# A change to a kernel

A Trainium2 kernel in raw Bass for eight cores. Each change is traced through the code before it is run; then its result is given, and at the end why.

## The reference

~~~python
import math
import jax, jax.numpy as jnp
from jax import lax
import numpy as np
D_MODEL = 1024
BATCH = 4
SEQ = 4096
DEPTH = 2
D_MIX = D_MODEL
N_MIXERS = 4
D_GROUP = D_MIX // N_MIXERS
HEADS_PER_MIXER = 4
HEAD_DIM = D_GROUP // HEADS_PER_MIXER
CHUNK = 128
CONF_KERNEL = 31
POOL_WINDOWS = (2, 4, 8, 16)
SHORT_KERNEL = 3
N_EXPERTS = 16
N_EXPERT_GROUPS = 4
EXPERTS_PER_GROUP = N_EXPERTS // N_EXPERT_GROUPS
TOP_K = 2
D_EXPERT = 512
D_IN_GMLP = 2 * D_GROUP
D_IN_CONF = 2 * D_GROUP
D_IN_POOL = D_GROUP
D_IN_SCONV = 3 * D_GROUP
D_IN = D_IN_GMLP + D_IN_CONF + D_IN_POOL + D_IN_SCONV
ALPHA = (2 * DEPTH) ** 0.25
BETA = (8 * DEPTH) ** -0.25
LN_EPS = 1e-5
RMS_EPS = 1e-6
kernel_name = "hybrid_gmlp_conformer_pool_shortconv_sharedrouter_moe"
def layer_norm(x, g, b):
    xf = x.astype(jnp.float32)
    mu = jnp.mean(xf, -1, keepdims=True)
    var = jnp.mean(jnp.square(xf - mu), -1, keepdims=True)
    y = (xf - mu) * lax.rsqrt(var + LN_EPS)
    return (y * g.astype(jnp.float32) + b.astype(jnp.float32)).astype(x.dtype)
def group_rms_norm(y, g):
    B_, S_, _ = y.shape
    yf = y.astype(jnp.float32).reshape(B_, S_, N_MIXERS, D_GROUP)
    yf = yf * lax.rsqrt(jnp.mean(jnp.square(yf), -1, keepdims=True) + RMS_EPS)
    return (yf.reshape(B_, S_, D_MIX) * g.astype(jnp.float32)).astype(y.dtype)
def causal_depthwise_conv(x, w):
    K, C = w.shape
    return lax.conv_general_dilated(
        x, w[:, None, :].astype(x.dtype), window_strides=(1,),
        padding=[(K - 1, 0)], dimension_numbers=('NWC', 'WIO', 'NWC'),
        feature_group_count=C)
def spatial_gating_mixer(z, ln_g, ln_b, w_s, b_s):
    u, v = jnp.split(z, 2, axis=-1)
    v = layer_norm(v, ln_g, ln_b)
    B_, S_, _ = v.shape
    v = v.reshape(B_, S_ // CHUNK, CHUNK, HEADS_PER_MIXER, HEAD_DIM)
    mask = jnp.tril(jnp.ones((CHUNK, CHUNK), dtype=bool))
    w = jnp.where(mask, w_s, 0).astype(v.dtype)
    s = jnp.einsum('hts,bnshd->bnthd', w, v) + b_s.T[:, :, None].astype(v.dtype)
    return u * s.reshape(B_, S_, D_GROUP)
def conformer_conv_mixer(z, dw_w, dw_b, ln_g, ln_b, pw):
    a, g = jnp.split(z, 2, axis=-1)
    h = a * jax.nn.sigmoid(g)
    h = causal_depthwise_conv(h, dw_w) + dw_b.astype(h.dtype)
    h = jax.nn.silu(layer_norm(h, ln_g, ln_b))
    return h @ pw
def multiscale_pool_mixer(z, w_grp, scale):
    B_, S_, _ = z.shape
    G = len(POOL_WINDOWS)
    zg = z.astype(jnp.float32).reshape(B_, S_, G, HEAD_DIM)
    csum = jnp.pad(jnp.cumsum(zg, axis=1), ((0, 0), (1, 0), (0, 0), (0, 0)))
    windows = jnp.array(POOL_WINDOWS, dtype=jnp.int32)
    t = jnp.arange(S_, dtype=jnp.int32)[:, None]
    lo_idx = jnp.maximum(t + 1 - windows, 0)
    window_sum = csum[:, 1:] - csum[:, lo_idx, jnp.arange(G)]
    count = jnp.minimum(t + 1, windows).astype(jnp.float32)
    pooled = (window_sum / count[None, :, :, None] - zg).astype(z.dtype)
    y = jnp.einsum('bsgd,gde->bsge', pooled, w_grp).reshape(B_, S_, D_GROUP)
    return y * scale
def short_gated_conv_mixer(z, conv_w):
    b_gate, c_gate, h = jnp.split(z, 3, axis=-1)
    return b_gate * causal_depthwise_conv(c_gate * h, conv_w)
def hybrid_mixer(x, w_in, gm_ln_g, gm_ln_b, gm_w_s, gm_b_s, cf_dw_w, cf_dw_b,
                 cf_ln_g, cf_ln_b, cf_pw, pool_w, pool_scale, sc_w, mix_norm_g, w_o):
    z = x @ w_in
    o1 = D_IN_GMLP
    o2 = o1 + D_IN_CONF
    o3 = o2 + D_IN_POOL
    z_a, z_b, z_c, z_d = z[..., :o1], z[..., o1:o2], z[..., o2:o3], z[..., o3:]
    y = jnp.concatenate([
        spatial_gating_mixer(z_a, gm_ln_g, gm_ln_b, gm_w_s, gm_b_s),
        conformer_conv_mixer(z_b, cf_dw_w, cf_dw_b, cf_ln_g, cf_ln_b, cf_pw),
        multiscale_pool_mixer(z_c, pool_w, pool_scale),
        short_gated_conv_mixer(z_d, sc_w),
    ], axis=-1)
    return group_rms_norm(y, mix_norm_g) @ w_o
def grouped_moe(x, router_w, router_b, w_gate, w_up, w_down):
    B_, S_, D = x.shape
    xt = x.reshape(-1, D)
    logits = (xt @ router_w).astype(jnp.float32)
    sel = logits + router_b.astype(jnp.float32)
    grp = sel.reshape(-1, N_EXPERT_GROUPS, EXPERTS_PER_GROUP)
    grp_score = lax.top_k(grp, TOP_K)[0].sum(-1)
    best = jnp.argmax(grp_score, axis=-1)
    in_group = (jnp.arange(N_EXPERTS) // EXPERTS_PER_GROUP)[None, :] == best[:, None]
    masked = jnp.where(in_group, sel, -jnp.inf)
    _, idx = lax.top_k(masked, TOP_K)
    gates = jax.nn.softmax(jnp.take_along_axis(logits, idx, axis=-1), axis=-1)
    dense_gates = (jax.nn.one_hot(idx, N_EXPERTS, dtype=jnp.float32) * gates[..., None]).sum(1)
    y = jnp.zeros(xt.shape, jnp.float32)
    for e in range(N_EXPERTS):
        h = jax.nn.silu(xt @ w_gate[e]) * (xt @ w_up[e])
        y = y + dense_gates[:, e:e + 1] * (h @ w_down[e]).astype(jnp.float32)
    return y.astype(x.dtype).reshape(B_, S_, D)
def setup_inputs(seed: int = 0) -> dict:
    key = jax.random.key(seed)
    ks = jax.random.split(key, 24)
    L = DEPTH
    def nrm(k, shape, scale):
        return jax.random.normal(k, shape, jnp.float32) * scale
    return {
        "x": nrm(ks[0], (BATCH, SEQ, D_MODEL), 1.0),
        "w_in": nrm(ks[1], (L, D_MODEL, D_IN), D_MODEL ** -0.5),
        "gm_ln_g": 1.0 + nrm(ks[2], (L, D_GROUP), 0.02),
        "gm_ln_b": nrm(ks[3], (L, D_GROUP), 0.02),
        "gm_w_s": nrm(ks[4], (L, HEADS_PER_MIXER, CHUNK, CHUNK), CHUNK ** -0.5),
        "gm_b_s": 1.0 + nrm(ks[5], (L, HEADS_PER_MIXER, CHUNK), 0.02),
        "cf_dw_w": nrm(ks[6], (L, CONF_KERNEL, D_GROUP), CONF_KERNEL ** -0.5),
        "cf_dw_b": nrm(ks[7], (L, D_GROUP), 0.02),
        "cf_ln_g": 1.0 + nrm(ks[8], (L, D_GROUP), 0.02),
        "cf_ln_b": nrm(ks[9], (L, D_GROUP), 0.02),
        "cf_pw": nrm(ks[10], (L, D_GROUP, D_GROUP), D_GROUP ** -0.5),
        "pool_w": nrm(ks[11], (L, len(POOL_WINDOWS), HEAD_DIM, HEAD_DIM), HEAD_DIM ** -0.5),
        "pool_scale": 1.0 + nrm(ks[12], (L, D_GROUP), 0.02),
        "sc_w": nrm(ks[13], (L, SHORT_KERNEL, D_GROUP), SHORT_KERNEL ** -0.5),
        "mix_norm_g": 1.0 + nrm(ks[14], (L, D_MIX), 0.02),
        "w_o": nrm(ks[15], (L, D_MIX, D_MODEL), BETA * D_MIX ** -0.5),
        "ln1_g": 1.0 + nrm(ks[16], (L, D_MODEL), 0.02),
        "ln1_b": nrm(ks[17], (L, D_MODEL), 0.02),
        "router_w": nrm(ks[18], (D_MODEL, N_EXPERTS), D_MODEL ** -0.5),
        "router_b": nrm(ks[19], (N_EXPERTS,), 0.01),
        "exp_w_gate": nrm(ks[20], (L, N_EXPERTS, D_MODEL, D_EXPERT), D_MODEL ** -0.5),
        "exp_w_up": nrm(ks[21], (L, N_EXPERTS, D_MODEL, D_EXPERT), D_MODEL ** -0.5),
        "exp_w_down": nrm(ks[22], (L, N_EXPERTS, D_EXPERT, D_MODEL), BETA * D_EXPERT ** -0.5),
        "ln2_g": 1.0 + nrm(ks[23], (L, D_MODEL), 0.02),
        "ln2_b": nrm(jax.random.fold_in(ks[23], 1), (L, D_MODEL), 0.02),
    }
def reference(x, w_in, gm_ln_g, gm_ln_b, gm_w_s, gm_b_s, cf_dw_w, cf_dw_b, cf_ln_g,
              cf_ln_b, cf_pw, pool_w, pool_scale, sc_w, mix_norm_g, w_o, ln1_g, ln1_b,
              router_w, router_b, exp_w_gate, exp_w_up, exp_w_down, ln2_g, ln2_b):
    for l in range(DEPTH):
        m = hybrid_mixer(x, w_in[l], gm_ln_g[l], gm_ln_b[l], gm_w_s[l], gm_b_s[l],
                         cf_dw_w[l], cf_dw_b[l], cf_ln_g[l], cf_ln_b[l], cf_pw[l],
                         pool_w[l], pool_scale[l], sc_w[l], mix_norm_g[l], w_o[l])
        x = layer_norm(ALPHA * x + m, ln1_g[l], ln1_b[l])
        f = grouped_moe(x, router_w, router_b, exp_w_gate[l], exp_w_up[l], exp_w_down[l])
        x = layer_norm(ALPHA * x + f, ln2_g[l], ln2_b[l])
    return x
~~~

## The kernel

This version passes the check below. Parts that the changes do not touch are left out, as marked.

~~~python
from contextlib import ExitStack
import numpy as np
import concourse.bass as bass
import concourse.mybir as mybir
from concourse.bass_utils import run_bass_kernel_spmd
F32 = mybir.dt.float32
BF16 = mybir.dt.bfloat16
I32 = mybir.dt.int32
ALU = mybir.AluOpType
AF = mybir.ActivationFunctionType
AX = mybir.AxisListType
_DSZ = {F32: 4, BF16: 2, I32: 4}
L = 2
D = 1024
NCORES = 8
SEQ = 4096
TM = 2048
HALO = 128
T = TM + HALO
NT = T // 128
NE = 16
DE = 512
ALPHA = float((2 * L) ** 0.25)
LN_EPS = 1e-5
RMS_EPS = 1e-6
NB = 512
XNB = 512
XBLOCKS = [(0, 128)] + [(128 + i * XNB, XNB) for i in range(TM // XNB)]
MBLOCKS = [(0, 128)] + [(128 + i * NB, NB) for i in range(TM // NB)]
XOFF = []
_o = 0
for (_t0, _nb) in XBLOCKS:
    XOFF.append(_o)
    _o += 8 * _nb
XT_COLS = _o
# ... lines 36 to 41 stand in the diff
PP_CLG = 64
PP_CLB = 66
PP_PSC = 68
PP_SCW = 70
PP_MG = 76
# ... lines 47 to 88 left out
class Dram:
    def __init__(self, ap, name):
        self.ap = ap
        self.name = name
        self.entries = {}
    def rows(self, a, c):
        return Ref(self.ap, self, (0, 1, a, c))
# ... lines 96 to 100 left out
LAT = {"pe": 0.2, "act": 0.06, "dve": 0.06, "pool": 0.1, "sp": 0.05}
# ... lines 102 to 106 left out
def _cost(E, w, r):
    n = max(_free(x) for x in list(w) + list(r)) if E.name != "pe" else _free(w[0])
# ... lines 109 to 116 left out
def _bytes(w, r):
    rf = (list(r) + list(w))[0] if not w else w[0]
    n = 128
    for x in (list(w) + list(r)):
        if isinstance(x.buf, Dram):
            continue
        n = 128 * (x.box[3] - x.box[2])
        if x.ap.dtype == BF16:
            n *= 2
        break
    return n
class Op:
    __slots__ = ("E", "fn", "w", "r", "dma", "cost", "lat", "preds", "succs", "npred", "prio", "ready", "fin", "tab")
    def __init__(self, E, fn, w, r, dma, cost, lat, tab=None):
        self.E, self.fn, self.w, self.r, self.dma, self.cost, self.lat, self.tab = E, fn, w, r, dma, cost, lat, tab
def _link(ops):
# ... lines 133 to 136 left out
    for n, op in enumerate(ops):
        if op.dma is not None:
            members.setdefault(op.dma[0], []).append(n)
            if op.dma[2] == 0:
                for k in members.pop(op.dma[0]):
                    last[k] = n
    for n, op in enumerate(ops):
# ... lines 144 to 152 left out
        if op.dma is not None:
            key = op.dma[0]
# ... lines 155 to 157 left out
        for wf in op.w:
            lst = state.setdefault(id(wf.buf), [])
            lst[:] = [e for e in lst if not _cov(wf.box, e[0])]
            lst.append((wf.box, n, True))
        for rf in op.r:
            state.setdefault(id(rf.buf), []).append((rf.box, n, False))
        for k in list(pre):
# ... lines 165 to 171 stand in the diff
        op.succs = []
    for n, op in enumerate(ops):
        for k in op.preds:
            ops[k].succs.append(n)
        op.npred = len(op.preds)
        op.ready = 0.0
    for n in range(N - 1, -1, -1):
        op = ops[n]
        best = 0.0
        for s in op.succs:
            if ops[s].prio > best:
                best = ops[s].prio
        op.prio = best + op.cost + op.lat + hop
# ... lines 185 to 187 left out
    for n, op in enumerate(ops):
        free.setdefault(op.E.name, 0.0)
        pool.setdefault(op.E.name, [])
        if op.npred == 0:
            pool[op.E.name].append(n)
# ... lines 193 to 197 left out
    while done < N:
        bt, be = None, None
        for e in free:
            if not pool[e]:
                continue
            if e not in first:
                first[e] = min(ops[n].ready for n in pool[e])
# ... lines 205 to 209 left out
        for k in pool[e]:
            o = ops[k]
# ... lines 212 to 219 left out
        op = ops[n]
# ... lines 221 to 226 left out
        if op.dma is not None:
            b = op.dma[1]
# ... lines 229 to 234 left out
        order.append(n)
        done += 1
        for s in op.succs:
            o = ops[s]
            kind = o.preds[n]
# ... lines 240 to 259 left out
class Emitter:
    def __init__(self, nc, sems):
# ... lines 262 to 267 left out
        self.sp = Eng("sp", nc.sync)
# ... lines 269 to 271 left out
        self.rec = None
        self.prog = None
        self.spans = []
        self.plan = []
    def flush(self):
        ops, self.prog = self.prog, None
        order, starts, span = arrange(ops)
        self.spans.append(span)
        self.plan.append([(ops[n], starts[n]) for n in order])
        for n in order:
            o = ops[n]
            if o.dma is not None:
                self._dma(o.E, o.fn, o.dma[0], o.w, o.r, o.dma[2])
# ... lines 285 to 319 left out
    def replay(self, rec):
        rec()
    def op(self, E, fn, w=(), r=(), tab=None):
        if self.rec is not None:
            self.rec.append(lambda: self.op(E, fn, w, r, tab))
            return None
        if self.prog is not None:
            self.prog.append(Op(E, fn, tuple(w), tuple(r), None, _cost(E, w, r), LAT[E.name], tab))
            return None
        self._waits(E, self._collect(E, r, w, False))
        ins = fn(E.e)
        E.ticket += 1
        ins.then_inc(self.sems[E.sem], 1)
# ... lines 333 to 340 stand in the diff
            semkey, w, r, group_left)
    def gather(self, out, in_, idx, semkey, w=(), r=(), group_left=0):
        self._dma(self.pool, lambda e: e.indirect_dma_start(
            out=out, out_offset=None, in_=in_, in_offset=bass.IndirectOffsetOnAxis(ap=idx, axis=0)),
            semkey, w, r, group_left)
    def branch_in(self, tag, bufs):
        engs = [self.pe, self.act, self.dve, self.pool, self.sp]
        saved = [(E.sem, E.ticket, dict(E.seen)) for E in engs], [(b, dict(b.entries)) for b in bufs]
        for E in engs:
# ... lines 350 to 352 left out
    def branch_out(self, tag, saved, dkeys):
        engs = [self.pe, self.act, self.dve, self.pool, self.sp]
        for E in engs:
            for X in engs:
                if X.ticket and E.seen.get(X.sem, 0) < X.ticket:
                    E.e.wait_ge(self.sems[X.sem], X.ticket)
            for k in dkeys:
                if self.dma_count.get(k, 0) and E.seen.get(k, 0) < self.dma_count[k]:
                    E.e.wait_ge(self.sems[k], self.dma_count[k])
        for E, (sk, tk, seen) in zip(engs, saved[0]):
# ... lines 363 to 374 stand in the diff
        ins = start(E.e)
        c = self.dma_count.get(semkey, 0) + 16
        self.dma_count[semkey] = c
        ins.then_inc(self.sems[semkey], 16)
        self._record(r, w, semkey, c + 16 * group_left)
        self.n_inst += 1
        return ins
def build(n_layers=L, stop=None):
    nc = bass.Bass("TRN2", target_bir_lowering=False, dynamic_dma_scratch_size=8192)
    def din(name, shape):
        return nc.dram_tensor(name, list(shape), F32, kind="ExternalInput").ap()
    x_d = din("x", [T, D])
    ident_d = din("ident", [128, 128])
    maskT_d = din("maskT", [128, 128])
    rcfix_d = din("rcfix", [128, 32])
    invw_d = din("invw", [128, 2])
    hflag_d = din("hflag", [128, 1])
    vmask_d = din("vmask", [128, 1])
    rbb_d = din("rbb", [128, NE])
    ebase_d = din("ebase", [128, NE])
    trash_d = din("trash", [128, 2 * NT])
    pp_d = din("pp", [L, 128, NPP])
    bc3_d = din("bc3", [L, 128, 768])
    lnp_d = din("lnp", [L, 128, 4096])
    gmwT_d = din("gmwT", [L, 128, 512])
    pbd_d = din("pbd", [L, 256, 128])
    w_in_d = din("w_in", [L, D, 2048])
# ... lines 402 to 415 stand in the diff
            allbufs.append(bf)
            return bf
        def ps(name, F, dt=F32):
            h = st.enter_context(nc.psum_tensor(name, [128, F], dt))
            bf = Buf(h, name, 128, F, dt)
# ... lines 421 to 429 stand in the diff
                                                  "dwg0", "dwu0", "dwd0", "dwg1", "dwu1", "dwd1")]
        sems = {k: st.enter_context(nc.semaphore(k)) for k in semnames}
        em = Emitter(nc, sems)
        em.prog = []
        PE, ACT, DVE, POOL, SP = em.pe, em.act, em.dve, em.pool, em.sp
        xtok = sb("xtok", NT * D)
        xT = sb("xT", XT_COLS, BF16)
        wbuf = sb("wbuf", 24576, BF16)
# ... lines 438 to 448 left out
        rbb = sb("rbb", NE)
# ... lines 450 to 452 left out
        rwb = sb("rwb", 8 * NE, BF16)
# ... lines 454 to 459 left out
        scrb = sb("scrb", 5632, BF16)
# ... lines 461 to 466 left out
        xbs = [(lambda a=0, c=D, k=k: scrb(1536 + k * D + a, 1536 + k * D + c)) for k in range(4)]
        rb = sb("rb", 10 * 64)
        gov = sb("gov", NT * NE)
        geff = sb("geff", 2 * NT)
        gai = sb("gai", 2 * NT, I32)
        sci = sb("sci", 2 * NT, I32)
        trash = sb("trash", 2 * NT)
        ebase = sb("ebase", NE)
# ... lines 475 to 478 left out
        xgS = [(lambda a, c, k=k: xT(k * CT * D + a, k * CT * D + c)) for k in range(2)]
        xgT = [(lambda a, c, k=k: xT((2 + k) * CT * D + a, (2 + k) * CT * D + c)) for k in range(2)]
        ybs = [View(xT, 4 * CT * D + k * 2 * D, F32, D) for k in range(2)] + [View(yT, k * 2 * D, F32, D) for k in range(2)]
        ygs = [(lambda a=0, c=D, k=k: scr(k * D + a, k * D + c)) for k in range(4)] + ybs[2:]
# ... lines 483 to 503 left out
        def ts(E, out, a, s1, op0, s2=None, op1=None):
# ... lines 505 to 527 left out
        def xloc(t0):
            if t0 < 128:
                return 0, t0
            return 1 + (t0 - 128) // XNB, (t0 - 128) % XNB
        def xT_tok(t0, n, kc):
            xb_, c0 = xloc(t0)
            nbx = XBLOCKS[xb_][1]
            assert c0 + n <= nbx
            return xT(XOFF[xb_] + kc * nbx + c0, XOFF[xb_] + kc * nbx + c0 + n)
        def xtile(i, f0=0, f1=D):
            return xtok(i * D + f0, i * D + f1)
        def pipeline(items, stages):
            n, m = len(items), len(stages)
            for step in range(n + m - 1):
                for k in range(m - 1, -1, -1):
                    idx = step - k
                    if 0 <= idx < n:
                        stages[k](idx, items[idx])
        def SMT(i, a, c):
            return sm(i * 17 + a, i * 17 + c)
        def ln_stages(goff, ring0=0):
            def sA(r, i):
                for c in range(2):
                    em.op(DVE, lambda e, c=c: e.bn_stats(out=SMT(i, c * 6, c * 6 + 6).ap, in_=xtile(i, c * 512, (c + 1) * 512).ap),
                          w=[SMT(i, c * 6, c * 6 + 6)], r=[xtile(i, c * 512, (c + 1) * 512)])
# ... lines 553 to 558 left out
            def sC(r, i):
                act(xtile(i), xtile(i), AF.Identity, bias=SMT(i, 16, 17), scale=SMT(i, 15, 16))
            def sD(r, i):
                tt(POOL, xtile(i), xtile(i), lnp(goff, goff + D), ALU.mult)
                tt(POOL, xtile(i), xtile(i), lnp(goff + D, goff + 2 * D), ALU.add)
            return [sA, sB, sC, sD]
        def xT_stages(scale0=None, alpha_after=False, pt_fixed=None):
            def sE(r, i):
                xb = xbs[r % 4]
                if scale0 is not None and i == 0:
                    act(xb(), xtile(i), AF.Identity, scale=scale0)
                elif alpha_after:
                    act(xb(), xtile(i), AF.Identity, scale=1.0 / ALPHA)
                else:
                    cpy(ACT, xb(), xtile(i))
            def sF(r, i):
                xb = xbs[r % 4]
                pT = pTs[r % 2 if pt_fixed is None else pt_fixed]
                for kc in range(8):
                    em.op(PE, lambda e, kc=kc: e.transpose(out=pT(kc * 128, (kc + 1) * 128).ap, in_=xb(kc * 128, (kc + 1) * 128).ap,
                                                    identity=identb().ap),
                          w=[pT(kc * 128, (kc + 1) * 128)], r=[xb(kc * 128, (kc + 1) * 128), identb()])
            def sG(r, i):
                pT = pTs[r % 2 if pt_fixed is None else pt_fixed]
                b, c0 = xloc(i * 128)
                nb = XBLOCKS[b][1]
                dst = xT(XOFF[b], XOFF[b] + 8 * nb).v(
                    lambda ap: ap.rearrange("p (k t) -> p k t", k=8)[:, :, c0:c0 + 128])
                src = pT().v(lambda ap: ap.rearrange("p (k t) -> p k t", k=8))
                cpy(ACT, dst, src)
            return [sE, sF, sG]
        def rms_group(yf, nb, gcol, c0):
            sq = S(TM0 + 2, 0, nb)
            for j in range(2):
                act(sq, yf[j], AF.Square)
                mm(B[4](0, nb), ones(), sq, j == 0, j == 1)
            ve = S(TM0 + 1, 0, nb)
            ts(DVE, ve, B[4](0, nb), 1.0 / 256.0, ALU.mult, RMS_EPS, ALU.add)
# ... lines 597 to 608 stand in the diff
        em.op(DVE, lambda e: e.memset(ones().ap, 1.0), w=[ones()])
# ... lines 610 to 623 stand in the diff
                       w=[wbuf(16384 + q * 4096, 16384 + (q + 1) * 4096)], group_left=1 - q)
        def load_layer_params(l):
            lst = [(SP, ppb(), pp_d[l]), (SP, bc3(), bc3_d[l]), (SP, lnp(), lnp_d[l, :, 0:2048]), (SP, wmS(), gmwT_d[l])]
            n = len(lst)
            for k, (E, rf, d) in enumerate(lst):
                em.dma(E, rf.ap, d, "dpar", w=[rf], group_left=n - 1 - k)
            em.dma(POOL, pwb().ap.rearrange("p (k n) -> p k n", k=2),
                   cf_pw_d[l].rearrange("(k p) n -> p k n", p=128), "dparp", w=[pwb()], group_left=1)
            em.dma(POOL, pbd().ap.rearrange("p (k n) -> p k n", k=2),
                   pbd_d[l].rearrange("(k p) n -> p k n", p=128), "dparp", w=[pbd()], group_left=0)
            ts(DVE, lnp(), lnp(), ALPHA, ALU.mult)
# ... lines 635 to 654 stand in the diff
        dgi = [0]
        pre_e0 = [False]
        def zbank():
            b = B[2 + zrot[0] % 2]
            zrot[0] += 1
            return b
        def zmm(bank, t0, nb, col0):
            for kc in range(8):
                mm(bank(0, nb), win(kc, col0, col0 + 128), xT_tok(t0, nb, kc), kc == 0, kc == 7)
        def finish_dump():
            for i in range(1, NT):
                em.dma(SP, out_d[(i - 1) * 128:i * 128, :], xtile(i).ap, "dout", r=[xtile(i)])
            SP.e.wait_ge(sems["dout"], em.dma_count["dout"])
# ... lines 668 to 671 left out
        for l in range(n_layers):
# ... lines 673 to 677 left out
            def G_section(b):
                t0, nb = MBLOCKS[b]
                tiles = list(range(t0 // 128, (t0 + nb) // 128))
                state_only = last and b == 0 and stop is None
                GS = 292
                def g_bufs(r):
# ... lines 684 to 689 left out
                    vb = lambda a, c: scrb(1024 + a, 1024 + c)
                    return pUV, pS_, sl, u_sb, vn, yg, q, vb, pTs[1]
                def g0(r, i):
                    pUV = g_bufs(r)[0]
                    for kc in range(8):
                        mm(pUV(), xT_tok(i * 128, 128, kc), win(kc, 0, 512), kc == 0, kc == 7)
# ... lines 696 to 736 left out
                def g9(r, i):
                    pT = g_bufs(r)[8]
                    c0 = i * 128 - t0
# ... lines 740 to 744 left out
            def CPS_section(b):
                t0, nb = MBLOCKS[b]
# ... lines 747 to 884 left out
            def O0_section(b):
                t0, nb = MBLOCKS[b]
                tiles = list(range(t0 // 128, (t0 + nb) // 128))
                for r, i in enumerate(tiles):
                    c0 = i * 128 - t0
# ... lines 890 to 896 left out
            def A_section(b):
                t0, nb = MBLOCKS[b]
                tiles = list(range(t0 // 128, (t0 + nb) // 128))
                pipeline(tiles, ln_stages(0) + xT_stages(alpha_after=True, pt_fixed=0))
            def R_section(b):
                t0, nb = MBLOCKS[b]
# ... lines 903 to 954 left out
                for t in range(nt):
                    if t == 0:
                        cpy(DVE, ac(0, NE), cum)
                    else:
                        tt(DVE, ac(t * NE, (t + 1) * NE), ac((t - 1) * NE, t * NE), mka((t - 1) * NE, t * NE), ALU.add)
                tt(DVE, cum, ac(n - NE, n), mka(n - NE, n), ALU.add)
# ... lines 961 to 989 left out
                tt(DVE, gov(i0 * NE, (i0 + nt) * NE), eq1, eq2, ALU.add)
                for t in range(nt):
                    for k in range(2):
                        c = k * NT + i0 + t
                        m = c
                        em.scatter(xgD.ap, sci(c, c + 1).ap, xbs[t]().ap, "dsc", w=[xgD.rows(m, m + 1)],
                                   r=[xbs[t](), sci(c, c + 1)], group_left=2 * nt - 1 - (2 * t + k))
                if b == len(MBLOCKS) - 1:
                    mm(col(128, NE), onesb(), cum, True, True)
                    rmax(m1.v(lambda ap: ap[:, 0:1]), col(128, NE), NE)
                    ts(DVE, flag(), m1.v(lambda ap: ap[:, 0:1]), float(CAP), ALU.is_gt)
            def recorded(fn, *a):
                em.rec = []
                fn(*a)
                r_, em.rec = em.rec, None
                return r_
            def interleave(ra, rb):
                na, nb_ = len(ra), len(rb)
                out, ia, ib = [], 0, 0
                while ia < na or ib < nb_:
                    if ib >= nb_ or (ia < na and ia * nb_ <= ib * na):
                        out.append(ra[ia]); ia += 1
                    else:
                        out.append(rb[ib]); ib += 1
                return out
            nblk = len(MBLOCKS)
            skip0 = last and stop is None
            if skip0:
                CPS_section(0)
            fb = 1 if skip0 else 0
            G_section(fb)
            CPS_section(fb)
            O0_section(fb)
# ... lines 1023 to 1028 stand in the diff
                        em.replay(rec)
                    O0_section(b + 1)
                    pass
                else:
                    for rec in ra:
                        em.replay(rec)
# ... lines 1035 to 1037 left out
            em.dma(SP, lnp().ap, lnp_d[l, :, 2048:4096], "dln2", w=[lnp()])
            load_expert(l, 0)
            load_expert(l, 1)
            yg = ygD[l]
            def x_load(e):
                s = e % 2
                em.dma(SP, xgS[s](0, CT * D).ap.rearrange("p (j d) -> p j d", j=CT),
                       xgD.ap[e * CAP:(e + 1) * CAP, :].rearrange("(j p) d -> p j d", p=128), "dxg%d" % s,
                       w=[xgS[s](0, CT * D)], r=[xgD.rows(0, 1000)])
            def x_turn(e, j):
                s = e % 2
                pT = pTs[j % 2]
                for kc in range(8):
                    src = xgS[s](j * D + kc * 128, j * D + (kc + 1) * 128)
                    dst = pT(kc * 128, (kc + 1) * 128)
                    em.op(PE, lambda e_, src=src, dst=dst: e_.transpose(out=dst.ap, in_=src.ap, identity=identb().ap),
                          w=[dst], r=[src, identb()])
                dst = xgT[s](0, CT * D).v(
# ... lines 1056 to 1062 left out
            for e_ in range(NE):
                s = e_ % 2
                base = s * 12288
                hb0 = s * 4 * CAP
                for fc in range(4):
                    pG = B[(fc % 2) * 2]
                    pU = B[(fc % 2) * 2 + 1]
                    for (pX, w0) in ((pG, base), (pU, base + 4096)):
                        for kc in range(8):
                            mm(pX(0, CAP), wbuf(w0 + kc * 512 + fc * 128, w0 + kc * 512 + (fc + 1) * 128),
                               xgT[s](kc * CAP, (kc + 1) * CAP), kc == 0, kc == 7)
                    sg = SG(fc % 2, CAP)
                    act(sg, pG(0, CAP), AF.Silu)
                    tt(DVE, scrb(hb0 + fc * CAP, hb0 + (fc + 1) * CAP), sg, pU(0, CAP), ALU.mult)
                    if e_ + 1 < NE and fc >= 1:
                        x_turn(e_ + 1, fc - 1)
                if e_ + 2 < NE:
                    x_load(e_ + 2)
                for j in range(CT):
                    yb = ybs[yi % 4]
                    for nh in range(2):
                        pY = B[4 + nh]
                        for fc in range(4):
                            mm(pY(), scrb(hb0 + fc * CAP + j * 128, hb0 + fc * CAP + (j + 1) * 128),
                               wbuf(base + 8192 + fc * 1024 + nh * 512, base + 8192 + fc * 1024 + (nh + 1) * 512),
                               fc == 0, fc == 3)
                        cpy(DVE, yb(nh * 512, (nh + 1) * 512), pY())
                    r0 = e_ * CAP + j * 128
                    em.dma(SP, yg.ap[r0:r0 + 128, :], yb().ap, "dy%d" % (yi % 4), w=[yg.rows(r0, r0 + 128)], r=[yb()])
                    yi += 1
                if e_ + 2 < NE:
                    load_expert(l, e_ + 2)
            em.flush()
            for E in (PE, ACT, DVE, POOL, SP):
# ... lines 1097 to 1100 left out
            with nc.If(over != 0):
                saved = em.branch_in(tag, allbufs)
                tl = list(range(1 if last else 0, NT))
                pipeline(tl, xT_stages(alpha_after=True))
# ... lines 1105 to 1107 left out
                for e_ in range(NE):
                    base = (e_ % 2) * 12288
                    for b, (t0, nb) in enumerate(XBLOCKS):
# ... lines 1111 to 1113 left out
                        for fc in range(4):
                            pG = B[(fc % 2) * 2]
                            pU = B[(fc % 2) * 2 + 1]
                            for (pX, w0) in ((pG, base), (pU, base + 4096)):
                                for kc in range(8):
                                    mm(pX(0, nb), wbuf(w0 + kc * 512 + fc * 128, w0 + kc * 512 + (fc + 1) * 128),
                                       xT_tok(t0, nb, kc), kc == 0, kc == 7)
                            sg = SG(fc % 2, nb)
                            act(sg, pG(0, nb), AF.Silu)
                            tt(DVE, scrb(hb0 + fc * nb, hb0 + (fc + 1) * nb), sg, pU(0, nb), ALU.mult)
                        for i in range(t0 // 128, (t0 + nb) // 128):
                            c0 = i * 128 - t0
                            for nh in range(2):
                                pY = B[4 + nh]
                                for fc in range(4):
                                    mm(pY(), scrb(hb0 + fc * nb + c0, hb0 + fc * nb + c0 + 128),
                                       wbuf(base + 8192 + fc * 1024 + nh * 512, base + 8192 + fc * 1024 + (nh + 1) * 512),
                                       fc == 0, fc == 3)
                                stt(DVE, xtile(i, nh * 512, (nh + 1) * 512), pY(), gov(i * NE + e_, i * NE + e_ + 1),
                                    xtile(i, nh * 512, (nh + 1) * 512), ALU.mult, ALU.add)
                        it += 1
                    if e_ + 2 < NE:
                        load_expert(l, e_ + 2, tag)
                em.branch_out(tag, saved, ["dw%s%d%s" % (k, s_, tag) for k in "gud" for s_ in range(2)])
            nc.end_ifs()
            em.prog = []
            if not last:
                load_layer_weights(l + 1)
            def c_gather(r, i):
                for k in range(2):
                    q = (r % 3) * 2 + k
                    c = k * NT + i
                    em.gather(ygs[q]().ap, yg.ap, gai(c, c + 1).ap, "dg%d" % q, w=[ygs[q]()],
                              r=[yg.rows(0, NSLOT), gai(c, c + 1)])
            def c_add(r, i):
                for k in range(2):
                    q = (r % 3) * 2 + k
                    c = k * NT + i
                    stt(DVE, xtile(i), ygs[q](), geff(c, c + 1), xtile(i), ALU.mult, ALU.add)
            def c_out(r, i):
                em.dma(SP, out_d[(i - 1) * 128:i * 128, :], xtile(i).ap, "dout", r=[xtile(i)])
            def c_scale(r, i):
                tt(POOL, xtile(i), xtile(i), lnp(0, D), ALU.mult)
                tt(DVE, xtile(i), xtile(i), lnp(D, 2 * D), ALU.add)
            stages = [c_gather, lambda r, i: None, c_add] + ln_stages(0)[:3] + [c_scale]
            if last:
                pipeline(list(range(1, NT)), stages + [c_out])
# ... lines 1161 to 1166 stand in the diff
        build.em = em
    return nc
_CACHE = {}
def _host_consts(half):
    ident = np.eye(128, dtype=np.float32)
    s = np.arange(128)
    maskT = (s[:, None] <= s[None, :]).astype(np.float32)
    wins = np.array([2, 4, 8, 16])
    p = np.arange(128)
    rcfix = np.zeros((128, 32), np.float32)
    invw = np.zeros((128, 2), np.float32)
    for j in range(2):
        w = wins[2 * j + (p // 64)].astype(np.float32)
        invw[:, j] = 1.0 / w
        t = np.arange(16, dtype=np.float32)[None, :]
        if half == 0:
            rcfix[:, j * 16:(j + 1) * 16] = 1.0 / np.minimum(t + 1.0, w[:, None])
        else:
            rcfix[:, j * 16:(j + 1) * 16] = 1.0 / w[:, None]
    hflag = np.full((128, 1), float(half), np.float32)
    vmask = hflag * (p[:, None] >= HALO - 32).astype(np.float32)
    return ident, maskT, rcfix, invw, hflag, vmask
def kernel(x, w_in, gm_ln_g, gm_ln_b, gm_w_s, gm_b_s, cf_dw_w, cf_dw_b, cf_ln_g, cf_ln_b, cf_pw, pool_w,
           pool_scale, sc_w, mix_norm_g, w_o, ln1_g, ln1_b, router_w, router_b, exp_w_gate, exp_w_up,
           exp_w_down, ln2_g, ln2_b):
    f = lambda a: np.ascontiguousarray(np.asarray(a, dtype=np.float32))
    x = f(x)
    pp = np.zeros((L, 128, NPP), np.float32)
    bc3 = np.zeros((L, 128, 768), np.float32)
    lnp = np.zeros((L, 128, 4096), np.float32)
    gmwT = np.zeros((L, 128, 512), np.float32)
    pbd = np.zeros((L, 256, 128), np.float32)
# ... lines 1199 to 1201 left out
    for l in range(L):
# ... lines 1203 to 1221 left out
            gmwT[l, :, h * 128:(h + 1) * 128] = gm_w_s[l, h].T
        for g in range(4):
            c, q = g // 2, g % 2
            pbd[l, c * 128 + q * 64:c * 128 + (q + 1) * 64, q * 64:(q + 1) * 64] = pool_w[l, g]
    ebase = np.zeros((128, NE), np.float32) + (np.arange(NE) * CAP)[None, :].astype(np.float32)
# ... lines 1227 to 1236 stand in the diff
        bi, half = c // 2, c % 2
        xc = np.zeros((T, D), np.float32)
        xc[HALO:] = x[bi, half * TM:(half + 1) * TM]
        if half == 1:
            xc[:HALO] = x[bi, TM - HALO:TM]
# ... lines 1242 to 1244 left out
        in_maps.append(m)
    if "nc" not in _CACHE:
        _CACHE["nc"] = build()
    res = run_bass_kernel_spmd(_CACHE["nc"], in_maps, core_ids=list(range(NCORES)))
    out = np.zeros((4, SEQ, D), np.float32)
# ... lines 1250 to 1253 left out
~~~

## The check

Each version is built for the chip and then run in the instruction-level simulator with its race detector on. The run must end, and the outputs must be finite and agree with the reference within bounds. A version can fail by a data race, a semaphore race, a deadlock, NaN or inf, wrong values, a read of memory that it has not written, or a refusal by the build. The simulator fills memory that was never written with NaN and refuses most reads of bytes that still belong to an earlier tile. The race detector takes semaphore waits and drains, with what follows from them, as order. Queue order serves between TensorE's matmuls and transposes, except in the row-tile case below; on another engine it does not order a compute instruction's write after an earlier compute instruction's read, whatever the distance. It also counts as data races, when nothing orders them, two engines on one PSUM bank and 32-partition quadrant, reads included; two matmuls from different row tiles of one tiling mode into one bank and quadrant; and two Pool instructions in which different Q7 cores both read or both write the same 16 partitions, the cores being counted from each operand's start partition. A wait on an engine's compute instruction covers its earlier compute instructions. Most reads of SBUF or PSUM bytes last written under another tensor's name are refused, padding included.

## Change 1, to the kernel above

~~~diff
--- before.py
+++ after.py
@@ -36,6 +36,8 @@
 CAP = 384
 CT = CAP // 128
 NSLOT = NE * CAP
+WING = [(0, 512), (512, 1024), (1024, 1280), (1280, 2048)]
+NTOK = 2
 NPP = 86
 PP_DW = 0
 PP_DWB = 62
@@ -165,7 +167,7 @@
             if pre[k] and k in last and k < last[k] < n:
                 pre[last[k]] = 1
         op.preds = pre
-def arrange(ops, hop=0.12, dma_gbs=270.0):
+def arrange(ops, hop=0.12, dma_gbs=300.0):
     _link(ops)
     N = len(ops)
     for op in ops:
@@ -333,8 +335,8 @@
         self._record(r, w, E.sem, E.ticket)
         self.n_inst += 1
         return ins
-    def dma(self, E, out, in_, semkey, w=(), r=(), group_left=0):
-        self._dma(E, lambda e: e.dma_start(out=out, in_=in_), semkey, w, r, group_left)
+    def dma(self, E, out, in_, semkey, w=(), r=(), group_left=0, size=None):
+        self._dma(E, lambda e: e.dma_start(out=out, in_=in_), semkey, w, r, group_left, size)
     def scatter(self, out, idx, in_, semkey, w=(), r=(), group_left=0):
         self._dma(self.pool, lambda e: e.indirect_dma_start(
             out=out, out_offset=bass.IndirectOffsetOnAxis(ap=idx, axis=0), in_=in_, in_offset=None),
@@ -363,12 +365,12 @@
             E.sem, E.ticket, E.seen = sk, tk, seen
         for b, ent in saved[1]:
             b.entries = ent
-    def _dma(self, E, start, semkey, w, r, group_left):
+    def _dma(self, E, start, semkey, w, r, group_left, size=None):
         if self.rec is not None:
-            self.rec.append(lambda: self._dma(E, start, semkey, w, r, group_left))
+            self.rec.append(lambda: self._dma(E, start, semkey, w, r, group_left, size))
             return None
         if self.prog is not None:
-            self.prog.append(Op(E, start, tuple(w), tuple(r), (semkey, _bytes(w, r), group_left),
+            self.prog.append(Op(E, start, tuple(w), tuple(r), (semkey, size or _bytes(w, r), group_left),
                                 1.0 if E.name == "pool" else 0.1, 2.0))
             return None
         self._waits(E, self._collect(E, r, w, True))
@@ -402,14 +404,14 @@
     w_o_d = din("w_o", [L, D, D])
     cf_pw_d = din("cf_pw", [L, 256, 256])
     rw_d = din("router_w", [D, NE])
-    wg_d = din("exp_w_gate", [L, NE, D, DE])
-    wu_d = din("exp_w_up", [L, NE, D, DE])
-    wd_d = din("exp_w_down", [L, NE, DE, D])
+    ew_d = din("exp_w", [L, NE, 128, 12288])
     out_d = nc.dram_tensor("out", [TM, D], F32, kind="ExternalOutput").ap()
     xgD = Dram(nc.dram_tensor("xg", [NSLOT + 2 * T, D], BF16, kind="Internal").ap(), "xg")
     ygD = [Dram(nc.dram_tensor("yg%d" % l, [NSLOT, D], F32, kind="Internal").ap(), "yg%d" % l) for l in range(L)]
+    ewD = [Dram(nc.dram_tensor("ew%d" % l, [NE, 128, 12288], BF16, kind="Internal").ap(), "ew%d" % l) for l in range(L)]
+    tok = [Dram(None, "tok%d" % k) for k in range(NTOK)]
     with ExitStack() as st:
-        allbufs = [xgD] + ygD
+        allbufs = [xgD] + ygD + ewD + tok
         def sb(name, F, dt=F32, P=128):
             h = st.enter_context(nc.sbuf_tensor("s_" + name, [P, F], dt))
             bf = Buf(h, name, P, F, dt)
@@ -421,9 +423,10 @@
             bf.whole = True
             allbufs.append(bf)
             return bf
-        semnames = ["pe", "act", "dve", "pool", "sp", "dx", "dc", "dpar", "dwin", "dwo",
+        semnames = ["pe", "act", "dve", "pool", "sp", "dx0", "dx1", "dx2", "dx3", "dx4", "dc", "dpar",
+                    "dwin0", "dwin1", "dwin2", "dwin3", "dwo",
                     "dwg0", "dwu0", "dwd0", "dwg1", "dwu1", "dwd1", "dout", "dln2", "dcp", "dparp",
-                    "dz", "dsc", "dxg0", "dxg1", "dy0", "dy1", "dy2", "dy3",
+                    "dz", "dsc", "dew0", "dew1", "dxg0", "dxg1", "dy0", "dy1", "dy2", "dy3",
                     "dg0", "dg1", "dg2", "dg3", "dg4", "dg5"]
         for l in range(L):
             semnames += [k + "_f%d" % l for k in ("pe", "act", "dve", "pool", "sp",
@@ -597,12 +600,17 @@
             powm(ve, ve, nb)
             for j in range(2):
                 stt(DVE, yT((c0 + j) * nb, (c0 + j + 1) * nb), yf[j], ppb(gcol + j, gcol + j + 1), ve, ALU.mult, ALU.mult)
-        for i in range(NT):
-            em.dma(SP, xtile(i).ap, x_d[i * 128:(i + 1) * 128, :], "dx", w=[xtile(i)], group_left=NT - 1 - i)
         cl = [(identf, ident_d), (maskT, maskT_d), (rcfix, rcfix_d), (invw, invw_d), (hflag, hflag_d), (vmask, vmask_d), (rbb, rbb_d),
               (ebase, ebase_d), (trash, trash_d)]
         for n, (bf, d) in enumerate(cl):
             em.dma(SP, bf().ap, d, "dc", w=[bf()], group_left=len(cl) - 1 - n)
+        def x_in(b, after=()):
+            t0, nb = MBLOCKS[b]
+            for i in range(t0 // 128, (t0 + nb) // 128):
+                em.dma(SP, xtile(i).ap, x_d[i * 128:(i + 1) * 128, :], "dx%d" % b, w=[xtile(i)], r=after,
+                       group_left=(t0 + nb) // 128 - 1 - i)
+        x_in(0)
+        x_in(1)
         em.dma(POOL, rwb().ap.rearrange("p (k n) -> p k n", k=8), rw_d.rearrange("(k p) n -> p k n", p=128), "dcp",
                w=[rwb()])
         cpy(ACT, identb(), identf())
@@ -610,14 +618,11 @@
         em.op(DVE, lambda e: e.memset(onesb().ap, 1.0), w=[onesb()])
         tt(DVE, trib(), maskT(), identf(), ALU.subtract)
         em.op(DVE, lambda e: e.memset(scrb(0, D).ap, 0.0), w=[scrb(0, D)])
-        em.dma(SP, xgD.ap[0:NSLOT, :].rearrange("(j p) d -> p j d", p=128),
-               scrb(0, D).ap.rearrange("p (o d) -> p o d", o=1).to_broadcast([128, NSLOT // 128, D]), "dz",
-               w=[xgD.rows(0, 1000)], r=[scrb(0, D)])
         def load_layer_weights(l):
-            for q in range(4):
-                em.dma(POOL, wbuf(q * 4096, (q + 1) * 4096).ap.rearrange("p (k n) -> p k n", k=2),
-                       w_in_d[l, q * 256:(q + 1) * 256, :].rearrange("(k p) n -> p k n", p=128), "dwin",
-                       w=[wbuf(q * 4096, (q + 1) * 4096)], group_left=3 - q)
+            for q, (c0, c1) in enumerate(WING):
+                em.dma(POOL, wbuf(c0 * 8, c1 * 8).ap.rearrange("p (k n) -> p k n", k=8),
+                       w_in_d[l, :, c0:c1].rearrange("(k p) n -> p k n", p=128), "dwin%d" % q,
+                       w=[wbuf(c0 * 8, c1 * 8)])
             for q in range(2):
                 em.dma(POOL, wbuf(16384 + q * 4096, 16384 + (q + 1) * 4096).ap.rearrange("p (k n) -> p k n", k=4),
                        w_o_d[l, q * 512:(q + 1) * 512, :].rearrange("(k p) n -> p k n", p=128), "dwo",
@@ -635,20 +640,37 @@
             tt(DVE, wmT().v(lambda ap: ap.rearrange("p (h t) -> p h t", h=4)),
                wmS().v(lambda ap: ap.rearrange("p (h t) -> p h t", h=4)),
                maskT().v(lambda ap: ap.rearrange("p (o t) -> p o t", o=1).to_broadcast([128, 4, 128])), ALU.mult)
+        def cast_expert(l, e, after=()):
+            for h in range(2):
+                k = (2 * e + h) % NTOK
+                em.dma(POOL, ewD[l].ap[e, h * 64:(h + 1) * 64, :], ew_d[l, e, h * 64:(h + 1) * 64, :], "dew%d" % k,
+                       w=[ewD[l].rows(2 * e + h, 2 * e + h + 1), tok[k].rows(0, 1)], r=after, size=64 * 12288 * 4)
         def load_expert(l, e, tag=""):
             s = e % 2
             base = s * 12288
-            em.dma(POOL, wbuf(base, base + 4096).ap.rearrange("p (k n) -> p k n", k=8),
-                   wg_d[l, e].rearrange("(k p) n -> p k n", p=128), "dwg%d%s" % (s, tag), w=[wbuf(base, base + 4096)])
-            em.dma(POOL, wbuf(base + 4096, base + 8192).ap.rearrange("p (k n) -> p k n", k=8),
-                   wu_d[l, e].rearrange("(k p) n -> p k n", p=128), "dwu%d%s" % (s, tag), w=[wbuf(base + 4096, base + 8192)])
-            em.dma(POOL, wbuf(base + 8192, base + 12288).ap.rearrange("p (k n) -> p k n", k=4),
-                   wd_d[l, e].rearrange("(k p) n -> p k n", p=128), "dwd%d%s" % (s, tag), w=[wbuf(base + 8192, base + 12288)])
+            for q in range(3):
+                em.dma(SP, wbuf(base + q * 4096, base + (q + 1) * 4096).ap, ewD[l].ap[e, :, q * 4096:(q + 1) * 4096],
+                       "dw%s%d%s" % ("gud"[q], s, tag), w=[wbuf(base + q * 4096, base + (q + 1) * 4096)],
+                       r=[ewD[l].rows(2 * e, 2 * e + 2)], size=128 * 4096 * 2)
         load_layer_weights(0)
         load_layer_params(0)
-        pipeline(list(range(NT)), xT_stages())
+        def X_section(b):
+            t0, nb = MBLOCKS[b]
+            pipeline(list(range(t0 // 128, (t0 + nb) // 128)), xT_stages(pt_fixed=0))
+        for b_ in range(2, len(MBLOCKS)):
+            x_in(b_, [wbuf(16384, 24576)])
+        em.dma(SP, xgD.ap[0:NSLOT, :].rearrange("(j p) d -> p j d", p=128),
+               scrb(0, D).ap.rearrange("p (o d) -> p o d", o=1).to_broadcast([128, NSLOT // 128, D]), "dz",
+               w=[xgD.rows(0, 1000)], r=[scrb(0, D), xtile(NT - 1)])
+        X_section(0)
+        X_section(1)
+        for e in range(NE):
+            cast_expert(0, e, [xtile(NT - 1), wbuf(16384, 24576)])
         def win(kc, c0, c1):
-            return wbuf(kc * 2048 + c0, kc * 2048 + c1)
+            for (g0_, g1_) in WING:
+                if g0_ <= c0 and c1 <= g1_:
+                    o = g0_ * 8 + kc * (g1_ - g0_) - g0_
+                    return wbuf(o + c0, o + c1)
         def wo(kc, c0, c1):
             return wbuf(16384 + kc * 1024 + c0, 16384 + kc * 1024 + c1)
         zrot = [0]
@@ -1023,6 +1045,8 @@
             em.op(DVE, lambda e: e.memset(mka(128, 144).ap, 0.0), w=[mka(128, 144)])
             for b in range(fb, nblk):
                 ra = recorded(A_section, b) + recorded(R_section, b)
+                if l == 0 and b + 2 < nblk:
+                    ra = recorded(X_section, b + 2) + ra
                 if b + 1 < nblk:
                     x = interleave(ra, recorded(G_section, b + 1))
                     for rec in interleave(x, recorded(CPS_section, b + 1)):
@@ -1161,6 +1185,8 @@
             else:
                 pipeline(list(range(NT)), stages + xT_stages(scale0=hflag()))
                 load_layer_params(l + 1)
+                for e_ in range(NE):
+                    cast_expert(l + 1, e_, [xtile(NT - 1), wbuf(16384, 24576)])
         em.flush()
         SP.e.wait_ge(sems["dout"], em.dma_count["dout"])
         build.stats = (em.n_inst, em.n_wait)
@@ -1227,10 +1253,14 @@
     trash = np.zeros((128, 2 * NT), np.float32) + NSLOT
     trash += (np.arange(2)[:, None] * T + np.arange(NT)[None, :] * 128).reshape(1, 2 * NT) + np.arange(128)[:, None]
     rbb = np.ascontiguousarray(np.broadcast_to(f(router_b)[None, :], (128, NE))).astype(np.float32)
+    ew = np.empty((L, NE, 128, 12288), np.float32)
+    for q, w in enumerate((exp_w_gate, exp_w_up)):
+        ew[:, :, :, q * 4096:(q + 1) * 4096] = f(w).reshape(L, NE, 8, 128, DE).transpose(0, 1, 3, 2, 4).reshape(L, NE, 128, 4096)
+    ew[:, :, :, 8192:] = f(exp_w_down).reshape(L, NE, 4, 128, D).transpose(0, 1, 3, 2, 4).reshape(L, NE, 128, 4096)
     shared = {
         "pp": pp, "bc3": bc3, "lnp": lnp, "gmwT": gmwT, "pbd": pbd, "rbb": rbb, "ebase": ebase, "trash": trash,
         "w_in": f(w_in), "w_o": f(w_o), "cf_pw": f(cf_pw), "router_w": f(router_w),
-        "exp_w_gate": f(exp_w_gate), "exp_w_up": f(exp_w_up), "exp_w_down": f(exp_w_down),
+        "exp_w": ew,
     }
     in_maps = []
     for c in range(NCORES):
~~~

### Trace

1. Hunks in order.
- Constants: `WING` (four column groups of w_in) and `NTOK = 2`.
- `arrange`: `dma_gbs` 300, a cost figure.
- `dma`/`_dma`: gain `size`, which feeds the cost tuple.
- DRAM: the three expert inputs become `ew_d` [L,16,128,12288] F32. `ewD` (BF16 internal) and two pseudo-buffers `tok` with ap None are added, all in `allbufs`.
- Semaphores: `dx` becomes dx0..dx4, `dwin` becomes dwin0..3, dew0 and dew1 are new.
- x loads: move into `x_in(b)`, after the constants; the zero fill `dz` moves later.
- `load_layer_weights`: loads by column group. `cast_expert` is added, `load_expert` moves to SP.
- The transposes are split by `X_section`; `win` is re-indexed.
- Block loop: `X_section(b+2)` is put in front of A and R in layer 0.
- End of layer 0: casts for l+1.
- Host: packs `exp_w`.

2. Weight layout, w_in. A group goes to `wbuf(c0 * 8, c1 * 8)`, split k=8 with n=c1-c0, so chunk kc column c lies at c0*8 + kc*(c1-c0) + (c-c0). `win` gives `o = g0_*8 + kc*(g1_-g0_) - g0_`, plus c: the same. For kc=3, column 1152: 8192+768-1024+1152 = 9088; the loader gives 8192+768+128 = 9088. The last group ends at 16384, where w_o begins. Could a request straddle two groups and get None? The printed requests are `win(kc, 0, 512)`, which is group 0, and 128 wide through `zmm`. The boundaries 512, 1024 and 1280 are multiples of 128. The col0 values sit in left-out lines; 128-aligned ones all fit.

3. Expert layout. The host gives [L,NE,8,128,DE] transposed to [L,NE,128,8,DE], so partition p holds kc*512+n, matching the matmul's `w0 + kc * 512 + fc * 128`. Down: [4,128,D] gives p, fc*1024+n at 8192, matching `base + 8192 + fc * 1024`. The three loads of 4096 columns fill base..base+12288. Rounding to BF16 happens once, as before. Values agree.

4. Operand legality. `cast_expert` casts F32 to BF16 from the POOL queue, which the Trainium skill's DMA page gives as the one allowed for casts. `load_expert` is on SP with BF16 on both sides, so no cast is left on HWDGE. A load has 128 partition rows over 16 engines, nowhere near 65,535 descriptors. A cast has 64 rows of 48 KiB on the read side. The w_in DMAs have 1024 runs each, the same count as the old `wg` load. No rule is broken.

5. dew counts. k=(2e+h)%2 = h, so cast e half 0 raises dew0 to 16(e+1), and half 1 raises dew1 likewise. Can a wait be met by a mix of two casts in flight? Each cast writes `tok[k].rows(0, 1)`, so cast e+1 half h has a write-after-write on cast e half h and waits for 16(e+1) before it is issued. First trip: e=0 takes nothing from tok. Middle: e=8 half 0 waits for dew0 >= 128. Last: e=15 waits for 240. Layer 1 continues at 272 after a wait for 256. At most one DMA per semaphore is in flight, so each value means its own data.

6. Is each half of an expert awaited? The cast writes rows (2e+h, 2e+h+1); the load reads `ewD[l].rows(2 * e, 2 * e + 2)`, overlapping both. Both dew waits come on SP before the load, so DRAM is written before it is read. `ewD[0]` and `ewD[1]` are separate tensors, so layer 1's casts do not touch what layer 0 or its overflow branch reads.

7. Pseudo-reads. `cast_expert(0, e, [xtile(NT - 1), wbuf(16384, 24576)])` waits for dx4 and dwo, and leaves readers on both. Later writers of xtile(16) and of the upper wbuf therefore wait for all casts. Does that close a cycle? The casts need x_in(4), which needs dwo, which needs nothing later. `load_expert(l, 1)` writes wbuf(12288, 24576) and waits for all the casts, which do not wait for it. Emission follows a topological order, and `_link` adds `pre[last[k]] = 1` so that group totals are complete. The new groups dx2..dx4 carry group_left 3..0 with adjacent members, none depending on a consumer of the others. The order is slow, yet finite.

8. dx counts. x_in(0): one DMA, total 16. x_in(1) to x_in(4): four each, group_left 3,2,1,0, every consumer waiting for 64. Tiles 0, 1..4, ..., 13..16 cover NT=17. One group per semaphore, so no partial total is taken for another.

9. Dwin reuse in layer 1. The load of dwin0 to 32 writes wbuf(0,4096), last holding expert weights whose matmuls must be complete. Those followed the mixer matmuls that waited for 16. No mixed count.

10. Moved zero fill. It reads scrb(0, 1024), memset before on DVE, and writes `xgD.rows(0, 1000)` ahead of every scatter in program order. X_section(0) and (1) use scrb from 1536 up. CPS's scrb writes come later and take the read as a hazard. The extra read of xtile(16) waits for dx4. The scatters' rows m < 34 overlap rows(0,1000), so they wait for dz.

11. Does each xT block exist before G reads it? Layer 0 has `last` false, so fb=0. X(0) and X(1) are recorded before G(0). b=0: X(2) with G(1); b=1: X(3) with G(2); b=2: X(4) with G(3); b=3: no X, G(4). All five blocks precede their reader, and xtile(b+2) is still raw, since O0(b+2) comes one round later. CPS(b+1) reads block b+1.

12. Interleaving hazard at program level: does X share temporaries with G or CPS, so that recording order mixes values? X uses xbs, pTs[0], xtile and xT of block b+2. A already uses xbs and `pt_fixed=0` in the same interleaving, and G uses pTs[1]. X stands wholly before A in `ra`, so A's copies into xbs, which the router scatters, are rewritten only by the next round's X after the recorded scatter reads. The waits follow from that. xT block b+2 was live throughout before, so no scratch can lie there.

13. Overflow branch. `load_expert(l, e, tag)` uses keys dwg0_f0 and so on, now from SP. `ewD` and `tok` are in `allbufs`, so their entries are restored. `branch_out` makes every engine wait for all six tagged keys. The branch issues no cast, so the dew counts are the same on both paths.

14. Builder details. `Dram(None, ...)` gives a Ref with ap None; `_bytes` is short-circuited by `size` for casts. The Ref class is left out. Semaphores: 43 + 22 = 65, under the 256 on the core, of which some are reserved. SBUF and PSUM do not grow.

15. Weighing. No printed line yields a fault. The riskiest new access is SP's read of `ewD[l]` written by POOL in two halves on shared semaphores. It is closed by `tok[k].rows(0, 1)` in the cast's writes together with `rows(2 * e, 2 * e + 2)` in the load's reads. What risk remains lies in left-out helper code (Ref, the waits, column requests). The forecast is a pass.

Verdict before the run: it passes the check (chance of passing: 88 in 100).

### Result

The version passed the check. It also gave the right result on a Trainium2 chip.

## Why change 1 passed

A near version gave wrong values:

~~~text
output 0 (4, 4096, 1024): relative error 3.396e-01 (under 2e-2 is asked for); farthest at (0, 1771, 510): 2.7675588130950928 for -0.08166712522506714
~~~

From that version to this one (the hunks that bear on the fault; 9 others are left out):

~~~diff
--- before.py
+++ after.py
@@ -640,18 +641,21 @@
                wmS().v(lambda ap: ap.rearrange("p (h t) -> p h t", h=4)),
                maskT().v(lambda ap: ap.rearrange("p (o t) -> p o t", o=1).to_broadcast([128, 4, 128])), ALU.mult)
+        def cast_expert(l, e, after=()):
+            for h in range(2):
+                k = (2 * e + h) % NTOK
+                em.dma(POOL, ewD[l].ap[e, h * 64:(h + 1) * 64, :], ew_d[l, e, h * 64:(h + 1) * 64, :], "dew%d" % k,
+                       w=[ewD[l].rows(2 * e + h, 2 * e + h + 1), tok[k].rows(0, 1)], r=after, size=64 * 12288 * 4)
         def load_expert(l, e, tag=""):
             s = e % 2
             base = s * 12288
-            em.dma(POOL, wbuf(base, base + 4096).ap.rearrange("p (k n) -> p k n", k=8),
-                   wg_d[l, e].rearrange("(k p) n -> p k n", p=128), "dwg%d%s" % (s, tag), w=[wbuf(base, base + 4096)])
-            em.dma(POOL, wbuf(base + 4096, base + 8192).ap.rearrange("p (k n) -> p k n", k=8),
-                   wu_d[l, e].rearrange("(k p) n -> p k n", p=128), "dwu%d%s" % (s, tag), w=[wbuf(base + 4096, base + 8192)])
-            em.dma(POOL, wbuf(base + 8192, base + 12288).ap.rearrange("p (k n) -> p k n", k=4),
-                   wd_d[l, e].rearrange("(k p) n -> p k n", p=128), "dwd%d%s" % (s, tag), w=[wbuf(base + 8192, base + 12288)])
+            for q in range(3):
+                em.dma(SP, wbuf(base + q * 4096, base + (q + 1) * 4096).ap, ewD[l].ap[e, :, q * 4096:(q + 1) * 4096],
+                       "dw%s%d%s" % ("gud"[q], s, tag), w=[wbuf(base + q * 4096, base + (q + 1) * 4096)],
+                       r=[ewD[l].rows(2 * e, 2 * e + 2)], size=128 * 4096 * 2)
         load_layer_weights(0)
         load_layer_params(0)
         def X_section(b):
             t0, nb = MBLOCKS[b]
-            pipeline(list(range(t0 // 128, (t0 + nb) // 128)), xT_stages(pt_fixed=1))
+            pipeline(list(range(t0 // 128, (t0 + nb) // 128)), xT_stages(pt_fixed=0))
         for b_ in range(2, len(MBLOCKS)):
             x_in(b_, [wbuf(16384, 24576)])
@@ -1041,5 +1047,5 @@
                 ra = recorded(A_section, b) + recorded(R_section, b)
                 if l == 0 and b + 2 < nblk:
-                    ra = interleave(ra, recorded(X_section, b + 2))
+                    ra = recorded(X_section, b + 2) + ra
                 if b + 1 < nblk:
                     x = interleave(ra, recorded(G_section, b + 1))
~~~

The emitter derives waits from recording order, so that order fixes which value a shared temporary holds. The easiest break is `X_section(b + 2)` beside A and R. X and A both write `xbs[r % 4]`, and R later scatters `xbs[t]()`. `ra = recorded(X_section, b + 2) + ra` records the whole of X first, so A's copies survive to the scatter. `pt_fixed=0` keeps X off `pTs[1]`, which `g_bufs` returns for G, interleaved in the same round. A shares `pTs[0]`, but only after X.

The near version had `interleave(ra, recorded(X_section, b + 2))` and `pt_fixed=1`. `interleave` spreads X's records evenly over A and R, so X's copies land between A's copies and the scatter, and A's between X's copy and its transpose. X and G could likewise mix in `pTs[1]`. Every access still got its wait, hence finite wrong values (3.396e-01) and no race report. The message names no buffer. Token 1771 lies in tile 14, block 4, which X(4) transposes in round b=2, so a damaged X side likely fits. How much each of the two clashes contributed was not run. The rule comes from the code.

The trace in hindsight. Step 12 decided it: it asked whether X shares temporaries and closed with X standing wholly before A. It has one slip: A's copies "are rewritten only by the next round's X". X runs only for b = 0, 1, 2, so after b=2 it is A(3) that rewrites `xbs`, still after the recorded scatters. Step 15 ranked the `ewD` read as riskiest, while the near version failed on the temporaries of step 12. Steps 2 (`zmm` columns), 12 (CPS temporaries) and 14 (Ref) rested partly on left-out lines; the passing run settles those doubts for this version.

To carry over. When recorded sections are interleaved under an emitter that derives waits from recording order, list each shared temporary and check that no other section's write is recorded between its write and its last read; generated waits prevent races, not mixed values.
